# A change to a kernel

A Trainium2 kernel in Tile. Each change is traced through the code before it is run; then its result is given, and at the end why.

## The inputs

From the reference program:

~~~python
D_MODEL = 1024
BATCH = 1
SEQ = 512
DEPTH = 2
A_HEADS = 8
A_HEAD_DIM = 64
IDX_HEADS = 8
IDX_DIM = 64
TOPK_MAX = 256
B_HEADS = 8
Q_RANK = 256
KV_RANK = 128
NOPE_DIM = 64
ROPE_DIM = 32
V_DIM = 64
ROPE_THETA = 10000.0
NUM_BUCKETS = 32
MAX_DISTANCE = 128
D_FF = 2816
CONV_WIDTH = 3
Q_BLOCK = 128
LN_EPS = 1e-5
RMS_EPS = 1e-6
DEEPNORM_ALPHA = (2 * DEPTH) ** 0.25
DEEPNORM_BETA = (8 * DEPTH) ** -0.25
A_WIDTH = A_HEADS * A_HEAD_DIM
B_WIDTH = B_HEADS * V_DIM
SPLIT_SIZES = (A_WIDTH, A_WIDTH, A_WIDTH, IDX_HEADS * IDX_DIM, IDX_DIM, IDX_HEADS,
               Q_RANK, KV_RANK, ROPE_DIM, D_MODEL, D_MODEL)
IN_WIDTH = sum(SPLIT_SIZES)
CHUNK = 64
N_A_LAYERS = DEPTH // 2
N_B_LAYERS = DEPTH - N_A_LAYERS
RET_HEADS = 8
RET_QK_DIM = D_MODEL // RET_HEADS
RET_V_DIM = 2 * RET_QK_DIM
RET_QK_WIDTH = RET_HEADS * RET_QK_DIM
RET_WIDTH = RET_HEADS * RET_V_DIM
RET_IN_WIDTH = 2 * RET_QK_WIDTH + 2 * RET_WIDTH
DIFF_HEADS = 8
DIFF_V_DIM = 2 * DIFF_HEAD_DIM
EPS = 1e-6
def setup_inputs(seed=0):
    out = dict(first_inputs(seed))
    for name, value in second_inputs(seed + 1).items():
        if name != "x":
            out[name + "_2"] = value
    return out
def setup_inputs(seed=0):
    import zlib
    import numpy as np
    out = dict(_drawn_inputs(seed))
    spreads = {}
    factors = {'rel_bias': 8.0,
     'b_ada': 4.835,
     'q_norm_g': 8.0,
     'kv_norm_g': 8.0,
     'conv_b': 8.0,
     'kv_norm_2': 3.154,
     'lam_q2_2': 25.488,
     'lam_k2_2': 200.0,
     'sub_norm_b_2': 119.314,
     'lam_k1_2': 4.104}
    for name, (base, spread) in spreads.items():
        noise = np.random.default_rng([zlib.crc32(name.encode()), seed]).standard_normal(out[name].shape)
        drawn = base * np.exp(spread * noise) if base else spread * noise
        out[name] = jnp.asarray(drawn.astype(out[name].dtype))
    for name, factor in factors.items():
        out[name] = (out[name] * factor).astype(out[name].dtype)
    return out
~~~

## The kernel

This version passes the check below. Parts that the changes do not touch are left out, as marked.

~~~python
import math
from contextlib import ExitStack
import numpy as np
import concourse.bass as bass
import concourse.tile as tile
from concourse import mybir
from concourse._compat import with_exitstack
F32 = mybir.dt.float32
F32R = mybir.dt.float32r
I32 = mybir.dt.int32
BF16 = mybir.dt.bfloat16
AF = mybir.ActivationFunctionType
ALU = mybir.AluOpType
P = 128
S = 512
D = 1024
KD = D // P
NT = S // P
DEPTH = 2
HEADS = 8
D_FF = 2816
NF = D_FF // P
BUCKETS = 32
TOPK = 128
ALPHA = (2 * DEPTH) ** 0.25
LN_EPS = 1e-5
RMS_EPS = 1e-6
RAW, RING = 3, 4
RET = 1.5
LATE, LATE2, END = 0, (1,), True
TOP0, TOP1, FB, FA, HOLD = 3, 1.2, 1, 0.8, 2
NEG = -1e30
TAKEN = -1e38
LAMBDA_INIT = 0.8 - 0.6 * math.exp(-0.3 * (DEPTH - 1))
_VECS = [("c", KD)]
for _l in range(DEPTH):
    _VECS += [(f"b_ada{_l}", 48), (f"ln1_g{_l}", KD), (f"ln1_b{_l}", KD), (f"ln2_g{_l}", KD), (f"ln2_b{_l}", KD),
              (f"qn{_l}", 2), (f"kvn{_l}", 1), (f"cw{_l}", 6 * NF), (f"cb{_l}", 2 * NF)]
_VECS += [("pre0", KD), ("pre1", KD), ("kvnorm", KD), ("sub", 1), ("relb", 16)]
VOFF, _o = {}, 0
for _n, _w in _VECS:
    VOFF[_n] = (_o, _w)
    _o += _w
NV = _o
def _t5_thresholds():
    n = np.arange(0, 512)
    ratio = np.log(np.maximum(n, 1) / 16.0) / math.log(8.0)
    bucket = np.where(n < 16, n, np.minimum(16 + np.floor(ratio * 16 + 1e-9).astype(np.int64), BUCKETS - 1))
    return [int(np.argmax(bucket >= b)) for b in range(BUCKETS)]
def _constants():
    f = np.float32
    out = {}
    out["ident"] = np.eye(P, dtype=f)
    r = np.arange(P)
    tri = np.zeros((P, S), f)
    tri[:, S - P:] = np.where(r[None, :] <= r[:, None], 0.0, NEG)
    out["tri"] = tri
    blk = np.zeros((P, S), f)
    blk[:, S - P:] = np.where(r[None, :] // 64 <= r[:, None] // 64, 0.0, NEG)
    out["blk"] = blk
    thr = _t5_thresholds()
    small = np.zeros((P, 4), f)
    small[:, 0] = [-1e8 if p % BUCKETS == 0 else thr[p % BUCKETS] for p in range(P)]
    half = np.arange(16, dtype=f)
    inv = np.power(f(10000.0), -half * f(2.0 / 32)).astype(f)
    small[:, 1] = inv[r % 16]
    small[:, 2] = np.where((r // 16) % 2 == 0, -1.0, 1.0)
    out["small"] = small
    gam = np.log1p(-np.exp2(-5.0 - np.arange(HEADS)))
    dec = np.zeros((HEADS, P, S))
    e = np.arange(S)[None, :] - r[:, None]
    for h in range(HEADS):
        dec[h] = np.where(e >= 0, np.exp(np.maximum(e, 0) * gam[h]), 0.0) * (P ** -0.5)
    out["decay"] = dec.astype(f)
    pos = np.arange(S, dtype=f)
    ra = np.power(f(10000.0), -np.arange(64, dtype=f) / f(64)).astype(f)
    anga = (pos[None, :] * ra[:, None]).astype(f).astype(np.float64)
    rb = np.power(f(10000.0), -np.arange(32, dtype=f) / f(32)).astype(f)
    angb = (pos[None, :] * rb[:, None]).astype(f).astype(np.float64)
    tabs = [np.concatenate([np.cos(anga)] * 2), np.concatenate([-np.sin(anga), np.sin(anga)]),
            np.concatenate([np.cos(angb)] * 4), np.concatenate([-np.sin(angb), np.sin(angb)] * 2)]
    out["rope2"] = np.stack(tabs).astype(f)
    return out
@with_exitstack
def kernel_body(ctx: ExitStack, tc: tile.TileContext, A: dict, out: bass.AP, upto=99, probe=None):
    nc = tc.nc
    const = ctx.enter_context(tc.tile_pool(name="const", bufs=1))
    wp = ctx.enter_context(tc.tile_pool(name="wp", bufs=RING))
    big = ctx.enter_context(tc.tile_pool(name="big", bufs=8))
    mid = ctx.enter_context(tc.tile_pool(name="mid", bufs=1))
    tiny = ctx.enter_context(tc.tile_pool(name="tiny", bufs=24))
    psum = ctx.enter_context(tc.tile_pool(name="psum", bufs=2, space=bass.MemoryType.PSUM))
    dram = ctx.enter_context(tc.tile_pool(name="dram", bufs=1, space=bass.MemoryType.DRAM))
    count = [0]
    def nm(s):
        count[0] += 1
        return f"{s}_{count[0]}"
    slots = {"t": 14, "l": 5, "pT": 10, "d": 8, "ada": 4, "acc": 2}
    def m_t(shape=(P, S), dt=F32, tag="t"):
        return mid.tile(list(shape), dt, tag=tag, name=nm(tag), bufs=slots[tag])
    def d_t(shape=(P, S), dt=F32):
        return m_t(shape, dt, "d")
    def from_dram(src, n=S, tag="d"):
        t = m_t(tag=tag)
        nc.sync.dma_start(t[:, :n], src)
        return t[:, :n] if n < S else t
    def spill(t, eng=nc.sync):
        d = dram.tile([P, S], F32, name=nm("keep"))
        eng.dma_start(d, t)
        return d
    def b_t(shape=(P, 4, S), dt=F32R):
        return big.tile(list(shape), dt, tag="b", name=nm("b"))
    banks = {"pj": 3, "lg": 2, "tr": 2, "po": 1}
    def ps_t(shape=(P, S), tag="pj"):
        return psum.tile(list(shape), F32, tag=tag, name=nm(tag), bufs=banks[tag])
    def all_banks():
        t = [ps_t(tag=tag) for tag in ("tr", "tr", "pj", "pj", "pj", "lg", "lg", "po")]
        return [t[2 * i:2 * i + 2] for i in range(NT)]
    class Feed:
        def __init__(self):
            self.q, self.due = [], 0.0
        def add(self, *gens):
            self.q += gens
        def tick(self, n=1):
            self.due += n
            while self.due >= 1 and self.q:
                try:
                    next(self.q[0])
                    self.due -= 1
                except StopIteration:
                    self.q.pop(0)
            if not self.q:
                self.due = 0.0
        def until(self, done):
            while not done():
                assert self.q
                self.tick(1 - self.due)
        def flush(self):
            while self.q:
                self.tick(1)
    bg = Feed()
    def s_t(shape):
        return tiny.tile(list(shape), F32, tag="s", name=nm("s"))
    act = nc.scalar.activation
    vts = nc.vector.tensor_scalar
    vtt = nc.vector.tensor_tensor
    stt = nc.vector.scalar_tensor_tensor
    def f(ap):
        return ap.bitcast(F32)
    def split_sb(src, hi, lo):
        act(hi, src, AF.Copy)
        vtt(lo, src, f(hi), op=ALU.subtract)
    def split_new(src, tag="t"):
        n = src.shape[-1]
        hi, lo = m_t(dt=F32R, tag=tag)[:, :n], m_t(dt=F32R, tag=tag)[:, :n]
        split_sb(src, hi, lo)
        return hi, lo
    mark = {}
    late = []
    def run_late():
        if late:
            with tc.issue_after(mark["PE"].ins):
                late.pop(0)()
    def mm3(ps, parts, start=True, stop=True):
        n = 3 * len(parts)
        i = 0
        for a, b in ((0, 2), (0, 3), (1, 2)):
            for p in parts:
                mark["PE"] = nc.tensor.matmul(ps, lhsT=p[a], rhs=p[b], start=start and i == 0,
                                              stop=stop and i == n - 1)
                i += 1
    def wload(src, n=1024, cols=None):
        raw = wp.tile([P, 1024], F32, tag="raw", name=nm("raw"), bufs=RAW)
        nc.sync.dma_start(raw[:, :n], src)
        if cols:
            for q in range(2):
                vtt(raw[:, q * S:(q + 1) * S], raw[:, q * S:(q + 1) * S], cols[q], op=ALU.mult)
        hi = wp.tile([P, 1024], F32R, tag="hi", name=nm("hi"))
        lo = wp.tile([P, 1024], F32R, tag="lo", name=nm("lo"))
        split_sb(raw[:, :n], hi[:, :n], lo[:, :n])
        return hi, lo
    def proj_T(hT, w, n=P):
        ps = ps_t()
        mm3(ps[:n], [(w[0][:, k * n:(k + 1) * n], w[1][:, k * n:(k + 1) * n], hT[0][k // 4][:, k % 4, :],
                      hT[1][k // 4][:, k % 4, :]) for k in range(KD)])
        return ps
    def proj_g(hT, src, done):
        w, ps = wload(src), ps_t()
        for n, (a, b) in enumerate(((0, 0), (0, 1), (1, 0))):
            for k in range(KD):
                nc.tensor.matmul(ps, lhsT=w[a][:, k * P:(k + 1) * P], rhs=hT[b][k // 4][:, k % 4, :],
                                 start=n == 0 and k == 0, stop=n == 2 and k == KD - 1)
            yield
        done(ps)
    def proj_first(hT, srcs, by_k=False):
        ws, pss = [wload(src) for src in srcs], [ps_t() for _ in srcs]
        for g in range(2):
            for w, ps in zip(ws, pss):
                t = slice(0, S) if by_k else slice(g * 256, (g + 1) * 256)
                ks = range(4 * g, 4 * g + 4) if by_k else range(KD)
                mm3(ps[:, t], [(w[0][:, k * P:(k + 1) * P], w[1][:, k * P:(k + 1) * P], hT[0][k // 4][:, k % 4, t],
                                hT[1][k // 4][:, k % 4, t]) for k in ks],
                    start=not by_k or g == 0, stop=not by_k or g == 1)
                if g == 0 and pss.index(ps) in LATE2:
                    run_late()
        return pss
    def cload(name, src, shape, dt=F32):
        t = const.tile(list(shape), dt, tag=name, name=name)
        nc.scalar.dma_start(t, src)
        return t
    ident = cload("ident", A["ident"], [P, P])
    vec = cload("vec", A["vec"], [P, NV])
    small = cload("small", A["small"], [P, 4])
    tri = cload("tri", A["tri"], [P, S])
    def V(name):
        o, w = VOFF[name]
        return vec[:, o:o + w]
    ones_f = const.tile([P, 2], F32, tag="ones_f", name="ones_f")
    nc.vector.memset(ones_f, 1.0)
    ones = const.tile([P, 2], F32R, tag="ones", name="ones")
    nc.vector.tensor_copy(ones, ones_f)
    mhalf = const.tile([P, 4], F32, tag="mhalf", name="mhalf")
    nc.vector.memset(mhalf, -0.5)
    def rows(src, n):
        return bass.AP(tensor=src.tensor, offset=src.offset, ap=[[0, P], [1, n]])
    def rsqrt(var, eps, n, mul=1.0):
        v = s_t([P, 4])
        nc.gpsimd.tensor_scalar(v[:, :n], var, mul, eps, op0=ALU.mult, op1=ALU.add)
        r = s_t([P, 4])
        mark["Pool"] = nc.gpsimd.tensor_tensor(r[:, :n], v[:, :n], mhalf[:, :n], op=ALU.pow)
        return r
    silu_c = const.tile([P, KD], F32, tag="silu_c", name="silu_c")
    act(silu_c, V("c"), AF.Silu)
    mod = {}
    def mod_acc(l, i, out):
        acc = [m_t(tag="acc"), m_t(tag="acc")]
        for k in range(KD):
            src = A["w_ada"][l, k * P:(k + 1) * P, i * D:(i + 1) * D]
            part = [m_t(tag="ada") for q in range(2)]
            for q in range(2):
                nc.sync.dma_start(part[q], src[:, q * S:(q + 1) * S])
            for q in range(2):
                if k == 0:
                    vts(acc[q], part[q], silu_c[:, 0:1], None, op0=ALU.mult)
                else:
                    stt(acc[q], part[q], silu_c[:, k:k + 1], acc[q], op0=ALU.mult, op1=ALU.add)
            yield
        out += [split_new(t) for t in acc]
        yield
        yield
    def col_sums(ps, acc):
        for k in range(ps.shape[1]):
            c = slice((k % 4) * P, (k % 4 + 1) * P)
            for a in range(2):
                nc.tensor.matmul(ps[:, k, :], lhsT=acc[k // 4][a][:, c], rhs=ones, start=a == 0, stop=a == 1)
    def mod_cols(l, i):
        acc = []
        yield from mod_acc(l, i, acc)
        ps = ps_t([P, KD, 2])
        col_sums(ps, acc)
        r = const.tile([P, KD], F32, tag=f"mod{i}", name=nm("mod"))
        vtt(r, ps[:, :, 0], V(f"b_ada{l}")[:, i * KD:(i + 1) * KD], op=ALU.add)
        mod[l, i] = r
    def mod_row(l, i, scale):
        acc = []
        yield from mod_acc(l, i, acc)
        d = dram.tile([1, D], F32, name=nm("row"))
        for q in range(2):
            brow = m_t(tag="ada")
            o = i * D + q * S
            nc.sync.dma_start(brow[0:1, :], A["b_ada"][l:l + 1, o:o + S])
            ps = ps_t()
            for a in range(2):
                nc.tensor.matmul(ps[0:2], lhsT=ones, rhs=acc[q][a], start=a == 0, stop=a == 1)
            g = m_t()
            vtt(g[0:1], ps[0:1], brow[0:1], op=ALU.add)
            vts(g[0:1], g[0:1], scale, None, op0=ALU.mult)
            nc.gpsimd.dma_start(d[0:1, q * S:(q + 1) * S], g[0:1])
        mod[l, i] = d[0]
    def to_T(z, tt, outs):
        for q in range(2):
            ps = ps_t([P, 4, P], "tr")
            for k in range(4):
                nc.tensor.transpose(ps[:, k, :], z[q][:, k * P:(k + 1) * P], ident)
            cols = slice(tt * P, (tt + 1) * P)
            for a, b, hT in outs:
                hf = m_t([P, 4, P], tag="l")
                for k in range(4):
                    c = q * 4 + k
                    act(hf[:, k, :], ps[:, k, :], AF.Identity, scale=a[:, c:c + 1],
                        bias=0.0 if b is None else b[:, c:c + 1])
                split_sb(hf, hT[0][q][:, :, cols], hT[1][q][:, :, cols])
    def new_hT():
        return [b_t(), b_t()], [b_t(), b_t()]
    def position_tables():
        pI = m_t(dt=I32)
        nc.sync.dma_start(pI, rows(A["positions"], S))
        pf = m_t()
        nc.vector.tensor_copy(pf, pI)
        rI = m_t(dt=I32)
        vtt(rI, pI, pI[:, 0:1].to_broadcast([P, S]), op=ALU.subtract)
        rel = m_t()
        nc.vector.tensor_copy(rel, rI)
        ang = m_t()
        vts(ang, pf, small[:, 1:2], None, op0=ALU.mult)
        tabs = []
        big_ = 12582912.0
        c1, c2 = 6.28125, float(np.float32(0.00193500518798828125))
        c3 = float(np.float32(2 * math.pi - c1 - c2))
        for turn, add in ((0.25, math.pi / 2), (0.0, 0.0)):
            k = m_t()
            vts(k, ang, 1.0 / (2 * math.pi), turn, op0=ALU.mult, op1=ALU.add)
            vts(k, k, big_, None, op0=ALU.add)
            vts(k, k, -big_, None, op0=ALU.add)
            r = m_t()
            stt(r, k, -c1, ang, op0=ALU.mult, op1=ALU.add)
            stt(r, k, -c2, r, op0=ALU.mult, op1=ALU.add)
            stt(r, k, -c3, r, op0=ALU.mult, op1=ALU.add)
            vts(r, r, add, 3.1415925, op0=ALU.add, op1=ALU.min)
            vts(r, r, -3.1415925, None, op0=ALU.max)
            t = const.tile([P, S], F32, tag=f"rope{len(tabs)}", name=f"rope{len(tabs)}")
            act(t, r, AF.Sin)
            tabs.append(t)
        vts(tabs[1], tabs[1], small[:, 2:3], None, op0=ALU.mult)
        return rel, tabs[0], tabs[1]
    bias_d = dram.tile([HEADS, S, S], F32, name="bias_d")
    def rel_bias(rel):
        rb = V("relb")
        dl = s_t([P, 8])
        vtt(dl, rb[:, 0:8], rb[:, 8:16], op=ALU.subtract)
        vts(dl, dl, 8.0, None, op0=ALU.mult)
        dh, dr = [s_t([P, 8]).bitcast(F32R) for _ in range(2)]
        nc.vector.tensor_copy(dh, dl)
        vtt(dr, dl, f(dh), op=ALU.subtract)
        tabs = [m_t([P, 4, P], F32R) for _ in range(2)]
        zero = m_t([P, 4, P], tag="ada")
        nc.vector.memset(zero, 0.0)
        for t, d in zip(tabs, (dh, dr)):
            nc.vector.tensor_copy(t, zero)
            for g in range(4):
                for q in range(4):
                    c = g * 32 + q * 8
# ... lines 343 to 347 left out
        for s in range(S // 16):
            n = (s // 8 + 1) * P
            ps = ps_t(tag="lg")
            for g in range(4):
                m = m_t(dt=F32R, tag="pT")
# ... lines 353 to 361 left out
            yield
    def softmax_rows(ps, mask, n, scale, l=None):
        l = m_t(tag="l") if l is None else l
        mx = s_t([P, 1])
        nc.vector.tensor_tensor_reduce(l[:, :n], ps[:, :n], mask, scale=-scale, scalar=3e38, op0=ALU.add,
                                       op1=ALU.min, accum_out=mx)
        sm = s_t([P, 1])
        act(l[:, :n], l[:, :n], AF.Exp, bias=mx, scale=-1.0, accum_out=sm)
        return l, sm
    def recip(x):
        r = s_t([P, 1])
        nc.vector.reciprocal(r, x)
        return r
    def new_pT(g):
        return [[m_t([P, 2, 256], F32R, "pT") for _ in range(2)] for _ in range(g + 1)]
    def p_to_T(p, i, pT):
        ps = ps_t([P, 4, P], "tr")
        for j in range(i + 1):
            nc.tensor.transpose(ps[:, j, :], p[:, j * P:(j + 1) * P], ident)
        c = slice((i % 2) * P, (i % 2 + 1) * P)
        for g in range(i // 2 + 1):
            m = min(2, i + 1 - 2 * g)
            hi, lo = [t[:, :m, c] for t in pT[g]]
            src = ps[:, 2 * g:2 * g + m, :]
            act(hi, src, AF.Copy)
            vtt(lo, src, f(hi), op=ALU.subtract)
    def attend(prep, vst, mask, scale, y, tick):
        units = [(h, i) for h in range(HEADS) for i in range(NT)]
        qk, soft, pT, po, masks = {0: prep(0)}, {}, {}, {}, {}
        for n in range(-2, len(units) + 6):
            if 0 <= n + 2 < len(units):
                masks[n + 2] = mask(*units[n + 2])
            if 0 <= n < len(units):
# ... lines 395 to 399 left out
                c = slice(i * P, w)
                ps = ps_t(tag="lg")
                mm3(ps[:, :w], [(q[0][:, c], q[1][:, c], k[0][:, :w], k[1][:, :w])])
                m = masks.pop(n)
                p, sm = softmax_rows(ps, m[0], w, scale, m[1])
                act(p[:, :w], p[:, :w], AF.Copy, scale=recip(sm))
                soft[n] = p
            if 0 <= n - 3 < len(units):
# ... lines 408 to 411 left out
            if 0 <= n - 5 < len(units) and units[n - 5][1] % 2:
                h, i = units[n - 5]
                g = i // 2
                if g == 0:
                    po[h] = ps_t(tag="po")
                w = pT.pop((h, g))
                for st in range(2 * g + 2):
                    o = P if st == 2 * g + 1 else 0
                    for a in range(2):
                        nc.tensor.matmul(po[h][:, g * 256 + o:(g + 1) * 256], lhsT=vst[h // 4][:, st, h % 4, :, :],
                                         rhs=w[st // 2][a][:, st % 2, o:], start=st == 0 and a == 0,
                                         stop=st == 2 * g + 1 and a == 1)
                if g == 1:
                    if h % 2 == 0:
                        y[h // 2] = m_t()
                    t = m_t(tag="l")
                    act(t[0:64], po[h][64:128], AF.Copy)
                    vtt(y[h // 2][(h % 2) * 64:(h % 2) * 64 + 64], po[h][0:64], t[0:64], op=ALU.add)
            if n >= 0:
                tick()
    def v_stack(vst, ps, tt):
        for g in range(2):
            src = ps[:, g * 256:(g + 1) * 256].rearrange("p (h d) -> p h d", h=4)
            act(vst[g][:, tt, :, 0, :], src, AF.Copy)
            vtt(vst[g][:, tt, :, 1, :], src, f(vst[g][:, tt, :, 0, :]), op=ALU.subtract)
    def new_vst():
        return [b_t([P, 4, 4, 2, 64]) for _ in range(2)]
    def mixer(l, hT, tabs):
# ... lines 440 to 451 left out
        def iq_split(j):
            psi = ps_iq[j] if j < 2 else proj_T(hT, wload(A["w_in"][l, 4 + j]))
            iq = m_t(dt=F32R), m_t(dt=F32R)
            act(iq[0], psi, AF.Copy)
            vtt(iq[1], psi, f(iq[0]), op=ALU.subtract)
            iqs[j] = iq
        iq_split(0)
        iq_split(1)
        psw = ps_t([P, NT, 32], "tr")
        for tt in range(NT):
            nc.tensor.transpose(psw[:, tt, :], ms[64:96, tt * P:(tt + 1) * P], ident[64:96, 64:96])
        iw = const.tile([P, NT, 8], F32, tag="iw", name=nm("iw"))
# ... lines 464 to 480 left out
        def norm_T(psl, gname, width, tick):
# ... lines 482 to 489 left out
            for i, r in enumerate(raw):
                ps = ps_t([P, NT, P], "tr")
                for tt in range(NT):
                    nc.tensor.transpose(ps[:, tt, :], r[:, tt * P:(tt + 1) * P], ident)
# ... lines 494 to 506 left out
            for i, o in enumerate(rT):
                for tt in range(NT):
                    vts(o[:, tt, :], o[:, tt, :], rs[:, tt:tt + 1], None, op0=ALU.mult)
                ps = ps_t([P, NT, P], "tr")
                for tt in range(NT):
                    nc.tensor.transpose(ps[:, tt, :], o[:, tt, :], ident)
                g = V(gname)[:, i:i + 1]
                nf = m_t([P, NT, P])
                act(nf, ps, AF.Copy, scale=g)
                hi, lo = d_t(dt=F32R), d_t(dt=F32R)
                split_sb(nf.rearrange("p a b -> p (a b)"), hi, lo)
# ... lines 518 to 524 left out
        for j in range(4):
# ... lines 526 to 529 left out
            for h in (2 * j, 2 * j + 1):
                hr = slice((h % 2) * 64, (h % 2) * 64 + 64)
                for i in range(1, NT):
                    n = (i + 1) * P
                    c = slice(i * P, n)
                    ps = ps_t(tag="lg")
                    mm3(ps[:, :n], [(iq[0][hr, c], iq[1][hr, c], ik[0][hr, :n], ik[1][hr, :n])])
                    r = m_t(tag="l")
                    act(r[:, :n], ps[:, :n], AF.Relu, scale=0.125)
                    if h == 0:
                        vts(sc[i][:, :n], r[:, :n], iw[:, i, 0:1], None, op0=ALU.mult)
                    else:
                        stt(sc[i][:, :n], r[:, :n], iw[:, i, h:h + 1], sc[i][:, :n], op0=ALU.mult, op1=ALU.add)
            if j == 0:
                kr = rope_key()
        sel = [tri[:, S - P:]]
        for i in range(1, NT):
            sel.append(const.tile([P, (i + 1) * P], BF16, tag=f"sel{i}", name=nm("sel")))
# ... lines 548 to 564 left out
        def gate(j, a, out):
            def done(ps):
                th = m_t()
                act(th, ps, AF.Tanh, scale=0.5)
                out[j] = spill(th)
            return proj_g(hT, A["w_in"][l, 20 + 2 * j + a], done)
# ... lines 571 to 574 left out
        def tick_t():
            top.tick(TOP0)
            feed.tick(3)
            bg.tick(1)
        if probe:
            probe("@norm", None)
        w = wload(A["w_in"][l, 1])
        psk = proj_T(hT, w)
        psq = []
        for c in (2, 3):
            bg.tick(2)
            top.tick(TOP0 / 2)
            w = wload(A["w_in"][l, c])
            psq.append(proj_T(hT, w))
        ckv = norm_T([psk], f"kvn{l}", 128, tick_t)[0]
        cq = norm_T(psq, f"qn{l}", 256, tick_t)
# ... lines 591 to 598 left out
        yb = {}
        wv = wload(A["w_uv"][l], S)
        vst = new_vst()
        for tt in range(NT):
# ... lines 603 to 605 left out
            v_stack(vst, ps, tt)
        wr = [wload(A["w_uqr"][l, a], S) for a in range(2)]
        qr = []
        for g in range(2):
# ... lines 610 to 621 left out
        def prep_b(h):
            j, o = divmod(h, 2)
            if o == 0:
                w = split_new(from_dram(A["w_nope"][l, j], 384))
                for b in range(2):
                    ps = ps_t()
                    if b:
                        mm3(ps, [(w[0][:, (a + 1) * P:(a + 2) * P], w[1][:, (a + 1) * P:(a + 2) * P], cq[a][0], cq[a][1])
                                 for a in range(2)])
                    else:
                        mm3(ps, [(w[0][:, :P], w[1][:, :P], ckv[0], ckv[1])])
                    t = m_t()
# ... lines 634 to 647 left out
        def va():
            vsa.extend(new_vst())
            for g in range(2):
                pv = [ps_t([P, 2, 256]) for _ in range(2)]
                ws = [wload(A["w_in"][l, 16 + 2 * g + kk]) for kk in range(2)]
                for tt in range(NT):
                    c = slice(tt * P, (tt + 1) * P)
# ... lines 655 to 664 left out
        def qk_a(j):
            qka[j] = []
            for a in range(2):
                def done(ps):
                    t = m_t(dt=F32R), m_t(dt=F32R)
                    act(t[0], ps, AF.Copy)
                    vtt(t[1], ps, f(t[0]), op=ALU.subtract)
                    qka[j].append(t)
                yield from proj_g(hT, A["w_in"][l, 8 + 2 * j + a], done)
        feed.add(*[gate(j, 1, tb) for j in range(KD - HOLD)], va(), qk_a(0))
        def tick_b():
            feed.tick(FB)
            top.tick(TOP1)
# ... lines 678 to 684 left out
        def branch(a, y, done):
            hi, lo = b_t(), b_t()
            for j in range(4):
                split_sb(y[j], hi[:, j, :], lo[:, j, :])
            for jj in range(4):
                w = wload(A["w_branch"][l, a, jj])
                for j in range(2):
                    ps = ps_t()
                    mm3(ps, [(w[0][:, (j * 4 + k) * P:(j * 4 + k + 1) * P], w[1][:, (j * 4 + k) * P:(j * 4 + k + 1) * P],
                              hi[:, k, :], lo[:, k, :]) for k in range(4)])
                    done(2 * jj + j, ps)
                    yield
        ya = {}
        mb = {}
        def done_b(j, ps):
            th = from_dram(tb[j], tag="t")
            stt(th, th, 1.0, ps, op0=ALU.add, op1=ALU.mult)
            mb[j] = spill(th)
        feed.add(qk_a(1), qk_a(2), qk_a(3), *[gate(j, 1, tb) for j in range(KD - HOLD, KD)], branch(1, yb, done_b))
        bg.add(mod_row(l, 2, 0.5), mod_cols(l, 3), mod_cols(l, 4))
        def prep_a(h):
            j, o = divmod(h, 2)
            feed.until(lambda: len(qka.get(j, [])) == 2)
            hr = slice(o * 64, o * 64 + 64)
            return [(t[0][hr], t[1][hr]) for t in qka[j]]
        def mask_a(h, i):
            n = (i + 1) * P
            b = d_t()[:, :n]
            nc.scalar.dma_start(b, bias_d[h, i * P:n, :n])
            nc.gpsimd.tensor_tensor(b[:, :n], b[:, :n], sel[i], op=ALU.add)
            return b[:, :n], b
        def tick_a():
            feed.tick(FA)
            bg.tick(1)
# ... lines 719 to 727 left out
        def done_a(j, ps):
            th, m = from_dram(ta[j]), from_dram(mb[j])
            stt(th, th, 1.0, ps, op0=ALU.add, op1=ALU.mult)
            vtt(th, th, m, op=ALU.add)
            split_sb(th, merged[j // 4 * 2][:, j % 4, :], merged[j // 4 * 2 + 1][:, j % 4, :])
# ... lines 733 to 735 left out
    def bcast_row(src, tag="d"):
        return [from_dram(rows(src[q * S:(q + 1) * S], S), tag=tag) for q in range(2)]
    def residual(xo, y):
        r = []
        for q in range(2):
            x, t = from_dram(xo[q]), m_t()
            stt(t, x, ALPHA, y[q], op0=ALU.mult, op1=ALU.add)
            r.append(t)
        return r
    def mean_rstd(x, eps=LN_EPS):
        st = s_t([P, 2, 6])
        for q in range(2):
            nc.vector.bn_stats(st[:, q, :], x[q])
        mv = s_t([P, 2])
        nc.vector.bn_aggr(mv, st)
        return mv[:, 0:1], rsqrt(mv[:, 1:2], eps, 1)[:, 0:1]
    def layer_norm(x):
        mu, r = mean_rstd(x)
        nm_ = s_t([P, 1])
        mark["Pool"] = nc.gpsimd.tensor_scalar(nm_, mu, r, -1.0, op0=ALU.mult, op1=ALU.mult)
        act(x[0], x[0], AF.Identity, scale=r, bias=nm_)
        vts(x[1], x[1], mu, r, op0=ALU.subtract, op1=ALU.mult)
    def gain_shift(z, gB, bB, eng):
        for q in range(2):
            eng.tensor_tensor(z[q], z[q], gB[q], op=ALU.mult)
            eng.tensor_tensor(z[q], z[q], bB[q], op=ALU.add)
    def keep_all(zs, g, b, new):
        gB, bB, after = bcast_row(g), bcast_row(b), mark["Pool"]
        for tt in range(NT):
            with tc.issue_after(after.ins):
                gain_shift(zs[tt], gB, bB, nc.gpsimd)
            yield
            new[tt] = [spill(t, nc.gpsimd) for t in zs[tt]]
            yield
    def affine(l, which, sh, sc):
        g, b = V(f"{which}_g{l}"), V(f"{which}_b{l}")
        a = const.tile([P, KD], F32, tag="aff_a", name=nm("aff_a"), bufs=2)
        c = const.tile([P, KD], F32, tag="aff_b", name=nm("aff_b"), bufs=2)
        stt(a, sc, 1.0, g, op0=ALU.add, op1=ALU.mult)
        stt(c, sc, 1.0, b, op0=ALU.add, op1=ALU.mult)
        vtt(c, c, sh, op=ALU.add)
        return a, c
    def out_proj(lhs, src, nk, consume, cols=None, tail=4):
        pss = all_banks()
        def go_(k, x, w, tt):
            c = slice(tt * P, (tt + 1) * P)
            for n, (a, b) in enumerate(((0, 0), (0, 1), (1, 0))):
                for q in range(2):
                    mark["PE"] = nc.tensor.matmul(pss[tt][q], lhsT=x[a][:, c], rhs=w[b][:, q * S:(q + 1) * S],
                                                  start=k == 0 and n == 0, stop=k == nk - 1 and n == 2)
        for k in range(nk - tail):
            w, x = wload(src(k), cols=cols), lhs(k)
            for tt in range(NT):
                go_(k, x, w, tt)
        ops = [(k, lhs(k), wload(src(k), cols=cols)) for k in range(nk - tail, nk)]
        for tt in range(NT):
            for n, (k, x, w) in enumerate(ops):
                go_(k, x, w, tt)
                if n == LATE and tt > 1:
                    run_late()
            consume(tt, pss[tt])
        if END and len(late) > 1:
            run_late()
    def rms_scale(z, x):
        ss = s_t([P, 2])
        for q in range(2):
            act(m_t(), x[q], AF.Square, accum_out=ss[:, q:q + 1])
        tot = s_t([P, 1])
        vtt(tot, ss[:, 0:1], ss[:, 1:2], op=ALU.add)
        r = rsqrt(tot, RMS_EPS, 1, mul=1.0 / D)
        act(z[0], x[0], AF.Copy, scale=r[:, 0:1])
        vts(z[1], x[1], r[:, 0:1], None, op0=ALU.mult)
    xr = [[A["x"][tt * P:(tt + 1) * P, q * S:(q + 1) * S] for q in range(2)] for tt in range(NT)]
# ... lines 809 to 818 left out
    for tt in range(NT):
        for q in range(2):
            ps = ps_t([P, 4, P], "tr")
            for k in range(4):
                c = q * S + k * P
# ... lines 824 to 827 left out
    for q in range(2):
        acc = wp.tile([P, 2, S], F32, tag="hi", name=nm("acc"))
        for kk in range(4):
            t = b_t([P, 2, 2, S], F32)
            for j in range(2):
# ... lines 833 to 835 left out
                if k == 0:
                    vts(acc, t[:, j], silu_c[:, 0:1], None, op0=ALU.mult)
                else:
                    stt(acc, t[:, j], silu_c[:, k:k + 1], acc, op0=ALU.mult, op1=ALU.add)
        w0.append(acc)
    ab = []
    for q in range(2):
        hi = wp.tile([P, 2, S], F32R, tag="hi", name=nm("acc_hi"))
        lo = wp.tile([P, 2, S], F32R, tag="lo", name=nm("acc_lo"))
        split_sb(w0[q], hi, lo)
        ps = ps_t([P, 8, 2])
        col_sums(ps, [(hi[:, i, :], lo[:, i, :]) for i in range(2)])
        t = const.tile([P, 2, 4], F32, tag=f"ab{q}", name=nm("ab"))
        for i in range(2):
            vtt(t[:, i, :], ps[:, 4 * i:4 * i + 4, 0], V("b_ada0")[:, i * KD + 4 * q:i * KD + 4 * q + 4], op=ALU.add)
        vts(t[:, 1, :], t[:, 1, :], 1.0, None, op0=ALU.add)
        ab.append(t)
    hT = new_hT()
    for q in range(2):
        for k in range(4):
            x = xT[q][:, k, :]
            if k % 2:
                act(x, x, AF.Identity, scale=ab[q][:, 1, k:k + 1], bias=ab[q][:, 0, k:k + 1])
            else:
                vts(x, x, ab[q][:, 1, k:k + 1], ab[q][:, 0, k:k + 1], op0=ALU.mult, op1=ALU.add)
            split_sb(x, hT[0][q][:, k, :], hT[1][q][:, k, :])
    if probe:
        probe("hT", f(hT[0][0][:, 0, :]))
        probe("cosr", cosr)
        probe("sinr", sinr)
    if upto <= 0:
        return
    for l in range(DEPTH):
        merged, gT = mixer(l, hT, (cosr, sinr))
        if probe:
            probe(f"merged{l}", f(merged[0][0]))
        if upto <= 1:
            return
        if probe:
            probe("@wout", None)
        sh2, sc2 = mod[l, 3], mod[l, 4]
        a, b = affine(l, "ln1", sh2, sc2)
        new, zs = [None] * NT, []
        hT = new_hT()
        def mixed(tt, ps):
            z = residual(xr[tt], ps)
            layer_norm(z)
            late.append(lambda: to_T(z, tt, [(a, b, hT)]))
            zs.append(z)
        out_proj(lambda k: merged[k], lambda k: A["w_out"][l, k * P:(k + 1) * P], KD, mixed, cols=gT)
        xr = new
        bg.add(keep_all(zs, A["ln_rows"][l, 0], A["ln_rows"][l, 1], new))
        aT = [t[:, k, :] for t in [b_t(dt=F32) for _ in range(4)] for k in range(4)] + [m_t() for _ in range(NF - 16)]
        cw, cb = V(f"cw{l}"), V(f"cb{l}")
        bg.add(mod_row(l, 5, 1.0))
        if l + 1 < DEPTH:
            bg.add(mod_cols(l + 1, 0), mod_cols(l + 1, 1))
        if probe:
            probe("@up", None)
        first = proj_first(hT, [A["w_up"][l, c] for c in range(3)])
        for j in range(NF):
            uu = []
            for a_ in range(2):
                bg.tick()
                c = 2 * j + a_
                ps = first[c] if c < 3 else proj_T(hT, wload(A["w_up"][l, c]))
                u = m_t(tag="l")
                act(u, ps, AF.Identity, scale=cw[:, 3 * c + 2:3 * c + 3], bias=cb[:, c:c + 1])
                for d in (1, 2):
                    stt(u[:, d:], ps[:, :S - d], cw[:, 3 * c + 2 - d:3 * c + 3 - d], u[:, d:], op0=ALU.mult,
                        op1=ALU.add)
                uu.append(u)
            act(uu[0], uu[0], AF.Silu)
            vtt(aT[j], uu[0], uu[1], op=ALU.mult)
        if probe:
            probe(f"aT{l}", aT[0])
        bg.flush()
        g2 = mod[l, 5]
        if l + 1 < DEPTH:
            sh1, sc1 = mod[l + 1, 0], mod[l + 1, 1]
        if probe:
            probe("@down", None)
        last = l + 1 == DEPTH
        if not last:
            a, b = affine(l, "ln2", sh1, sc1)
        gT = bcast_row(g2)
        if last:
            gB, bB = bcast_row(A["ln_rows"][l, 2], "t"), bcast_row(A["ln_rows"][l, 3], "t")
        new, zs = [None] * NT, []
        hT = new_hT()
        def fed(tt, ps):
            z = residual(xr[tt], ps)
            if not last:
                layer_norm(z)
                late.append(lambda: to_T(z, tt, [(a, b, hT)]))
                zs.append(z)
            else:
                mu, r = mean_rstd(z)
                y = [m_t(), m_t()]
                nm_ = s_t([P, 1])
                nc.gpsimd.tensor_scalar(nm_, mu, r, -1.0, op0=ALU.mult, op1=ALU.mult)
                act(z[1], z[1], AF.Identity, scale=r, bias=nm_)
                nc.gpsimd.tensor_tensor(z[1], z[1], gB[1], op=ALU.mult)
                stt(z[0], z[0], mu, gB[0], op0=ALU.subtract, op1=ALU.mult)
                nc.gpsimd.tensor_tensor(z[1], z[1], bB[1], op=ALU.add)
                stt(z[0], z[0], r, bB[0], op0=ALU.mult, op1=ALU.add)
                rms_scale(y, z)
                to_T(y, tt, [(V("pre0"), None, hT)])
                new[tt] = [spill(t) for t in z]
        out_proj(lambda k: split_new(aT[k], "pT"), lambda k: A["w_down"][l, k * P:(k + 1) * P], NF, fed,
                 cols=gT)
        xr = new
        if not last:
            bg.add(keep_all(zs, A["ln_rows"][l, 2], A["ln_rows"][l, 3], new))
        if upto <= 2 + l:
            return
    def rope_split(ps, cos, sin, half):
        t1, t2 = m_t(tag="acc"), m_t(tag="ada")
        vtt(t1, ps, cos, op=ALU.mult)
        for o in range(0, P, 2 * half):
            vtt(t2[o:o + half], ps[o + half:o + 2 * half], sin[o:o + half], op=ALU.mult)
            vtt(t2[o + half:o + 2 * half], ps[o:o + half], sin[o + half:o + 2 * half], op=ALU.mult)
        vtt(t1, t1, t2, op=ALU.add)
        hi, lo = m_t(dt=F32R), m_t(dt=F32R)
        split_sb(t1, hi, lo)
        return hi, lo
    cos2 = [const.tile([P, S], F32, tag=f"rope{i}", name=nm("rope2")) for i in range(2)]
# ... lines 963 to 967 left out
    def prep_r(h):
        qk = []
        def done(ps):
            qk.append(rope_split(ps, cos2[0], cos2[1], 64))
        if h == 0:
            for ps in proj_first(hT, [A["w_in_a"][h, a] for a in range(2)]):
                done(ps)
        else:
            for a in range(2):
                yield from proj_g(hT, A["w_in_a"][h, a], done)
        vh = [(m_t([P, 2, 256], F32R, "pT"), m_t([P, 2, 256], F32R, "pT")) for _ in range(2)]
        sg = [m_t([P, 2, 256]) for _ in range(2)]
        for which in range(2):
            pv = [ps_t([P, 2, 256]) for _ in range(2)]
            ws = [wload(A["w_in_a"][h, 2 + 2 * which + kk]) for kk in range(2)]
            for tt in range(NT):
                c = slice(tt * P, (tt + 1) * P)
# ... lines 985 to 988 left out
                if tt % 2:
                    g = tt // 2
                    if which == 0:
                        act(vh[g][0], pv[g], AF.Copy)
                        vtt(vh[g][1], pv[g], f(vh[g][0]), op=ALU.subtract)
                    else:
                        act(sg[g], pv[g], AF.Silu)
                yield
        ready[h] = qk, vh, sg
    def scores_r(qk, dec, sT):
        for j in range(NT):
            n = S - j * P
            ps = ps_t(tag="lg")
            c = slice(j * P, (j + 1) * P)
            mm3(ps[:, :n], [(qk[1][0][:, c], qk[1][1][:, c], qk[0][0][:, j * P:], qk[0][1][:, j * P:])])
            t = m_t(tag="l")
            vtt(t[:, :n], ps[:, :n], dec[:, :n], op=ALU.mult)
            split_sb(t[:, :n], sT[0][:, j, j * P:], sT[1][:, j, j * P:])
            yield
    def values_r(sT, vh, po, mv):
        for i in range(NT):
            c = slice(i * P, (i + 1) * P)
            o = po[i // 2][:, i % 2, :]
            mm3(o, [(sT[0][:, j, c], sT[1][:, j, c], vh[j // 2][0][:, j % 2, :], vh[j // 2][1][:, j % 2, :])
                    for j in range(i + 1)])
            st = s_t([P, 6])
            nc.vector.bn_stats(st, o)
            nc.vector.bn_aggr(mv[:, i, :], st)
            yield
    def finish_r(po, mv, sg):
        r = rsqrt(mv[:, :, 1], RMS_EPS, 4)
        ts = []
        for g in range(2):
            t = m_t([P, 2, 256])
            for i in (2 * g, 2 * g + 1):
                vts(t[:, i % 2, :], po[g][:, i % 2, :], mv[:, i, 0:1], r[:, i:i + 1], op0=ALU.subtract, op1=ALU.mult)
            vtt(t, t, sg[g], op=ALU.mult)
            ts.append(t)
        yield
        yield
        pst = [ps_t(tag="tr"), ps_t(tag="tr")]
        for g in range(2):
            for i in (2 * g, 2 * g + 1):
# ... lines 1032 to 1034 left out
            t = m_t(tag="l")
            act(t, pst[e], AF.Copy)
            goT.append(spill(t))
    feed, tail = Feed(), Feed()
    feed.add(*[prep_r(h) for h in range(HEADS)])
    for h in range(HEADS):
        feed.until(lambda: h in ready)
        qk, vh, sg = ready.pop(h)
        dec = from_dram(A["decay"][h])
        sT = b_t(), b_t()
        for _ in scores_r(qk, dec, sT):
            feed.tick(RET)
            tail.tick(1)
        tail.flush()
        po, mv = [ps_t([P, 2, 256], t) for t in ("po", "lg")], s_t([P, NT, 2])
        for _ in values_r(sT, vh, po, mv):
            feed.tick(RET)
        tail.add(finish_r(po, mv, sg))
    tail.flush()
    if probe:
        probe("go0", goT[0])
    def normed_out(lhs, src, nk, post, done):
        pB = bcast_row(post)
        def consume(tt, ps):
            ss = s_t([P, 2])
            for q in range(2):
                act(m_t(), ps[q], AF.Square, accum_out=ss[:, q:q + 1])
            tot = s_t([P, 1])
            vtt(tot, ss[:, 0:1], ss[:, 1:2], op=ALU.add)
            r = rsqrt(tot, RMS_EPS, 1, mul=1.0 / D)
            z = []
            for q in range(2):
                t, x = m_t(), from_dram(xr[tt][q])
                stt(t, ps[q], r[:, 0:1], pB[q], op0=ALU.mult, op1=ALU.mult)
                vtt(t, t, x, op=ALU.add)
                z.append(t)
            done(tt, z)
        out_proj(lhs, src, nk, consume)
    if probe:
        probe("@outa", None)
    hk, hq = new_hT(), new_hT()
    new, ys = [None] * NT, []
    def between(tt, z):
        y = [m_t(), m_t()]
        rms_scale(y, z)
        to_T(y, tt, [(V("kvnorm"), None, hk)])
        new[tt] = [spill(t) for t in z]
        ys.append(y)
    normed_out(lambda k: split_new(from_dram(goT[k]), "pT"), lambda k: A["w_out_a"][k * P:(k + 1) * P], 16,
               A["post"][0], between)
    for tt in range(NT):
        to_T(ys[tt], tt, [(V("pre1"), None, hq)])
    xr = new
    if probe:
        probe("x3", xr[0][0])
    if upto <= 4:
        return
    if probe:
        probe("@diff", None)
    cos3 = [const.tile([P, S], F32, tag=f"rope{i}", name=nm("rope3")) for i in range(2)]
    for i in range(2):
        nc.sync.dma_start(cos3[i], A["rope2"][2 + i])
    blk = const.tile([P, S], F32, tag="tri", name="blk")
    nc.sync.dma_start(blk, A["blk"])
    lamb = m_t([P, 4, 64])
    nc.sync.dma_start(lamb.rearrange("p a d -> p (a d)"), rows(A["lam"], 256))
    pr = m_t([P, 2, 64])
    vtt(pr, lamb[:, 0::2, :], lamb[:, 1::2, :], op=ALU.mult)
    sm = s_t([P, 2])
    nc.vector.tensor_reduce(sm, pr, axis=mybir.AxisListType.X, op=ALU.add)
    ex = s_t([P, 2])
    act(ex, sm, AF.Exp)
    nlam = const.tile([P, 1], F32, tag="lam", name="nlam")
    stt(nlam, ex[:, 1:2], -LAMBDA_INIT, ex[:, 0:1], op0=ALU.add, op1=ALU.subtract)
    subg = const.tile([P, 1], F32, tag="subg", name="subg")
    vts(subg, V("sub"), 0.5 * (1.0 - LAMBDA_INIT), None, op0=ALU.mult)
    go, ready = {}, {}
    def prep_d(h):
        k, q, gt, v = [], [], m_t(), []
        vT = m_t(tag="acc")
        if h == 0:
            pss = proj_first(hk, [A["w_b"][0, a] for a in range(2)])
            k.extend(rope_split(pss[0], cos3[0], cos3[1], 32))
            act(vT, pss[1], AF.Copy)
        else:
            yield from proj_g(hk, A["w_b"][h, 0], lambda ps: k.extend(rope_split(ps, cos3[0], cos3[1], 32)))
            yield from proj_g(hk, A["w_b"][h, 1], lambda ps: act(vT, ps, AF.Copy))
        ps = ps_t([P, NT, P], "tr")
        for tt in range(NT):
            nc.tensor.transpose(ps[:, tt, :], vT[:, tt * P:(tt + 1) * P], ident)
        for g in range(2):
            t = m_t([P, 2, 2, P], F32R)
            act(t[:, :, 0, :], ps[:, 2 * g:2 * g + 2, :], AF.Copy)
            vtt(t[:, :, 1, :], ps[:, 2 * g:2 * g + 2, :], f(t[:, :, 0, :]), op=ALU.subtract)
            v.append(t)
        yield from proj_g(hq, A["w_b"][h, 2], lambda ps: q.extend(rope_split(ps, cos3[0], cos3[1], 32)))
        def gate(ps):
            act(gt, ps, AF.Tanh, scale=0.5)
            stt(gt, gt, 1.0, ps, op0=ALU.add, op1=ALU.mult)
        yield from proj_g(hq, A["w_b"][h, 3], gate)
        ready[h] = k, q, v, gt
    def rows_d(h, i):
        k, q, _, _ = ready[h]
# ... lines 1138 to 1140 left out
        for a in range(2):
            hr = slice(a * 64, a * 64 + 64)
            ps = ps_t(tag="lg")
            mm3(ps[:, :n], [(q[0][hr, c], q[1][hr, c], k[0][hr, :n], k[1][hr, :n])])
            pp.append(softmax_rows(ps, blk[:, S - n:], n, 0.125))
# ... lines 1146 to 1151 left out
    def values_d(h, g, w):
        v, o, ss = ready[h][2], state[h][1], state[h][2]
        ps = ps_t([P, 2, 2, P], "po")
        for i in (2 * g, 2 * g + 1):
            for j in range(i + 1):
# ... lines 1157 to 1164 left out
    def finish_d(h):
        gt = ready.pop(h)[3]
        r0, o, ss = state.pop(h)
        vtt(ss, ss, r0, op=ALU.mult)
        vtt(ss, ss, r0, op=ALU.mult)
        r = rsqrt(ss, RMS_EPS, NT, mul=1.0 / P)
        vtt(r, r, r0, op=ALU.mult)
        for i in range(NT):
            vts(o[:, i, :], o[:, i, :], r[:, i:i + 1], None, op0=ALU.mult)
        yield
        ps = ps_t([P, NT, P], "tr")
        for i in range(NT):
            nc.tensor.transpose(ps[:, i, :], o[:, i, :], ident)
# ... lines 1178 to 1206 left out
    def store(tt, z):
        for q in range(2):
            nc.sync.dma_start(out[tt * P:(tt + 1) * P, q * S:(q + 1) * S], z[q])
# ... lines 1210 to 1212 left out
_IN_W = [512, 512, 512, 512, 64, 8, 256, 128, 32, D, D]
def _cols(w, cols):
    w = w[:, cols]
    return np.ascontiguousarray(w.reshape(-1, P, w.shape[1]).transpose(1, 0, 2).reshape(P, -1))
def _layout(x):
# ... lines 1218 to 1249 left out
    for l in range(DEPTH):
        t = []
        for j in range(NF):
            for b in (0, D_FF):
                t.append(_cols(x["w_up"][l], b + np.arange(j * P, (j + 1) * P)))
        up.append(np.stack(t))
    a["w_up"] = np.stack(up)
    for n in ("w_ada", "b_ada", "w_out", "w_down"):
        a[n] = x[n]
# ... lines 1259 to 1278 left out
    def col(v):
        return np.ascontiguousarray(v.reshape(-1, P).T)
    vec = {"c": col(x["c"][0])}
    for l in range(DEPTH):
# ... lines 1283 to 1288 left out
        vec[f"cb{l}"] = np.stack([x["conv_b"][l][t] for t in order], axis=1)
    vec["pre0"], vec["pre1"] = col(x["pre_norm_2"][0]), col(x["pre_norm_2"][1])
    vec["kvnorm"], vec["sub"] = col(x["kv_norm_2"]), col(x["sub_norm_b_2"][0])
    rb = x["rel_bias"]
    vec["relb"] = np.tile(np.concatenate([rb, np.concatenate([np.zeros((1, HEADS), rb.dtype), rb[:-1]])], axis=1),
# ... lines 1294 to 1297 left out
def kernel(**inputs):
# ... lines 1299 to 1304 left out
    for name, a in laid.items():
        arrays[f"in_{name}_dram"] = a
        aps[name] = nc.dram_tensor(f"in_{name}_dram", a.shape, mybir.dt.from_np(a.dtype), kind="ExternalInput").ap()
    out = nc.dram_tensor("out_0_dram", (S, D), F32, kind="ExternalOutput").ap()
# ... lines 1309 to 1313 left out
~~~

## The check

Each version is built for the chip and then run in the instruction-level simulator with its race detector on. The run must end, and the outputs must be finite and agree with the reference within bounds. A version can fail by a data race, a semaphore race, a deadlock, NaN or inf, wrong values, a read of memory that it has not written, or a refusal by the build. The simulator fills memory that was never written with NaN and refuses most reads of bytes that still belong to an earlier tile. Tile gives a tile its slot at its first write; tiles of one tag take their slots in the order in which the code first writes them, while other ready work may be reordered; a deadlock over slots is found when the kernel is built. The race detector takes semaphore waits and drains, with what follows from them, as order. Queue order serves between TensorE's matmuls and transposes, except in the row-tile case below; on another engine it does not order a compute instruction's write after an earlier compute instruction's read, whatever the distance. It also counts as data races, when nothing orders them, two engines on one PSUM bank and 32-partition quadrant, reads included; two matmuls from different row tiles of one tiling mode into one bank and quadrant; and two Pool instructions in which different Q7 cores both read or both write the same 16 partitions, the cores being counted from each operand's start partition. A wait on an engine's compute instruction covers its earlier compute instructions. Most reads of SBUF or PSUM bytes last written under another tensor's name are refused, padding included.

## Change 1, to the kernel above

~~~diff
--- before.py
+++ after.py
@@ -27,7 +27,7 @@
 RMS_EPS = 1e-6
 RAW, RING = 3, 4
 RET = 1.5
-LATE, LATE2, END = 0, (1,), True
+LATE, LATE2, END = -1, (0,), True
 TOP0, TOP1, FB, FA, HOLD = 3, 1.2, 1, 0.8, 2
 NEG = -1e30
 TAKEN = -1e38
~~~

### Trace

1. The diff has one hunk. `LATE` goes 0 → -1, which touches `if n == LATE and tt > 1` in `out_proj`. `LATE2` goes (1,) → (0,), which touches `pss.index(ps) in LATE2` in `proj_first`. `END` is unchanged. Affected are the `late` queue, the `to_T` closures in it, the z tiles (tag t, 14 slots) they read and the hT tiles (tag b) they write.

2. Old pops, layer 0 `w_out`: `mixed` appends m0..m3. With n = 0, tt=2 pops m0 and tt=3 pops m1. `END` finds two queued and pops m2. `proj_first` pops m3 after weight 1's first half. Four in, four out.

3. New pops: `enumerate(ops)` gives n = 0..3, so `n == -1` never holds. `END` makes a single test, `if END and len(late) > 1: run_late()`, and pops m0 only. `proj_first` pops m1 after ps index 0 at g=0. m2 and m3 stay queued.

4. Are the hT columns written before they are read? `proj_first`, g=0, first weight reads `t = slice(0, 256)`, which is row blocks 0 and 1. Only m0 has been traced, so columns 128:256 have no writer yet. At g=1, columns 256:512 have none either. No dependence can be drawn to a later write, so a simulated run would read bytes this hT never wrote. That is a fault on every schedule, but only once a build exists.

5. What becomes of the leftovers? `fed` in layer 0 appends f0..f3: m2,m3,f0..f3. `END` pops m2. The closure looks up `a`, `b`, `hT` when called, so it writes the new hT from an old z. The mixer's early projection lines are left out; the passing count in step 2, which leaves f3 over, implies one pop there, of m3. f0..f3 then remain.

6. Layer 1 `w_out` appends four more: f0..f3,m0..m3. `END` pops f0, and the `w_up` `proj_first` pops f1. Remaining: f2,f3,m0,m1,m2,m3. The next possible pop is `END` of the `w_down` `out_proj`, inside `tc.issue_after(mark["PE"].ins)`, hence behind its last matmul.

7. Do the held z tiles fit? `residual` makes each z as two `m_t()` tiles of tag t. Five of the six queued closures hold 10 of the 14 slots, since each release depends on every traced accessor, the later `to_T` included; the sixth, the last m3, is never popped, so its `to_T` is never traced. `keep_all` spilling the z of those five does not end their life.

8. In the same stretch `[m_t() for _ in range(NF - 16)]` gives aT[16..21], six more t tiles, first written by `vtt(aT[j], ...)`. 10 + 6 = 16 against 14. `mod_row(l, 5, 1.0)` also wants four t tiles from `split_new` plus `g`.

9. Could aT[16] and aT[17] be released early, so that four slots suffice? Their release is the split into pT for k=16 and 17. pT has 10 slots, five pairs, so those splits need earlier down matmuls to retire. Those matmuls write `all_banks()`, whose three pj tiles come after the pj tiles of every `proj_T` of the up loop. With aT[20] unwritten, its two u tiles stay in tag l (5 slots); the next pair fills four, and the loop ends at j = 21. Its pj banks are then passed on, the down matmuls start, and k=16 and 17 are split, so aT[20] and aT[21] get their slots. A cycle closes later, in `fed`: gB and bB take four t slots beside the 10, the z of `residual` waits for a t slot, the held z wait for the `to_T` popped at `END`, and that waits for a tr bank which `residual` has yet to read.

10. Layer 0 for comparison: m2 and m3 hold four slots, aT takes six, and one `mod_cols` split at tick 37 takes four more when only about three aT are written, so 11. Down: 8 fed tiles plus 4 held make 12. No cycle there.

11. The layer 1 mixer runs with f0..f3 holding 8 t slots. `iq_split(0)`, `iq_split(1)`, `yb` and `qk_a` share the other six. This may already deadlock, but norm_T, prep_b and other lines that decide the peak are left out. Step 9 does not need it.

12. Ranking: the missing hT columns are certain in a run but need a simulator. The slot cycle over tag t is met while the build schedules layer 1, at the latest at its feed-forward, from printed lines. Stale z into the new hT would be a later wrong value. Forecast: the build reports a deadlock; should its slot release prove looser, the unwritten read comes next.

Verdict before the run: it deadlocks (chance of passing: 2 in 100).

### Result

The version deadlocked.

~~~text
DeadlockException: Deadlock detected!
Tile rope2_3651_16302 (needed by I-16304, InstDMACopy from kernel.py::964) is waiting for a slot of tag 'rope0' of pool 'const' (bufs=1); all of that tag's slots are held by rope0_112.
Tile rope2_3652_16303 (needed by I-16305, InstDMACopy from kernel.py::964) is waiting for a slot of tag 'rope1' of pool 'const' (bufs=1); all of that tag's slots are held by rope1_124.
Tile blk_20754 (needed by I-20755, InstDMACopy from kernel.py::1098) is waiting for a slot of tag 'tri' of pool 'const' (bufs=1); all of that tag's slots are held by tri_81.
Tile ada_2751_11758 (needed by I-11760, InstDMACopy from kernel.py::241) is waiting for a slot of tag 'ada' of pool 'mid' (bufs=4); all of that tag's slots are held by ada_2733_11704, ada_2736_11713, ada_2741_11724, ada_2742_11725.
Tile acc_2739_11722 (needed by I-11728, InstTensorScalarPtr from kernel.py::244) is waiting for a slot of tag 'acc' of pool 'mid' (bufs=2); all of that tag's slots are held by acc_2614_11291, acc_2615_11292.
Tile t_1968_8799 (needed by I-8826, InstTensorScalarPtr from kernel.py::540) is waiting for a slot of tag 't' of pool 'mid' (bufs=14); all of that tag's slots are held by t_1895_8384, t_1897_8388, t_1904_8429, t_1906_8433, t_1913_8474, t_1915_8478, t_1922_8519, t_1924_8523, t_1956_8767, t_1957_8768, t_1958_8773, t_1961_8779, t_1962_8780, t_1967_8798.
Tile l_2002_8926 (needed by I-8927, InstActivation from kernel.py::538) is waiting for a slot of tag 'l' of pool 'mid' (bufs=5); all of that tag's slots are held by l_1975_8824, l_1977_8831, l_1981_8845, l_1983_8852, l_2000_8919.
Tile lg_2005_8936 (needed by I-8937, InstMatmult from kernel.py::169) is waiting for a slot of tag 'lg' of pool 'psum' (bufs=2); all of that tag's slots are held by lg_2001_8922, lg_2003_8929.
[cut]
~~~

## Trying a fix

Steps 3, 5 and 11 found this fault. Of the 14 holders that `t_1968` waits on at line 540, eight, `t_1895` to `t_1924`, fit z of f0..f3. With `LATE` = -1, `END` must pop until one closure remains for `proj_first`. The message is cut.

~~~diff
--- before.py
+++ after.py
@@ -795,5 +795,5 @@
                     run_late()
             consume(tt, pss[tt])
-        if END and len(late) > 1:
+        while END and len(late) > 1:
             run_late()
     def rms_scale(z, x):
~~~

Each four closures now give three pops at `END` and one after ps index 0, so the z tiles and hT columns are settled before their slots or bytes are needed. Row block 3 is written before g=1 reads it. The `tr` banks free once `consume` has read them. The risk is a left-out early projection that reads all columns in its first half, or slot pressure from later transposes; both look small against the restored count. Chance of passing: 90 in 100.

The patched version passed the check.

The pass confirms that draining to one closure at `END` closes the slot wait with `LATE` = -1 and `LATE2` = (0,) kept; it was not run on a chip. The patch cures the fault and adds no wait beyond the pops. The `to_T` of the first two row blocks stays behind the last matmul of `out_proj`, an overlap that the change itself gave up. The mixer's pop rests on left-out lines. The printed code shows no other place to mend.

## Why change 1 failed

The rule, from the message and the check: a tile waits while all its tag's slots are held, and a queued `to_T` that is traced later keeps its z tiles of tag t held until it has run. Before the change, the pops at tt=2 and tt=3, one at `END` and one in `proj_first` answered each four appended closures, so no closure crossed a mixer.

On a chip. The build stops while the instructions are being ordered, so no program exists and nothing reaches a chip.

The trace in hindsight. The forecast was right. Steps 3 and 5, with the release rule of step 7, account for the deadlock in the message, and they hold. The place differs: step 9 builds its cycle in `fed` of layer 1's feed-forward, while the message stops in layer 1's mixer. Step 11 had named that stretch and the eight slots and left it open; the result settles it. Step 9's own cycle was not run.

Steps 5 and 11 rest on left-out mixer lines. Step 4's unwritten hT columns were not run either. The patched version lacks that fault: at layer 0's `w_up`, three pops at `END` and one in `proj_first` after weight 0's first half write all four column blocks before their first reads.

To carry over. When a change moves or drops pops from a queue of deferred closures, count appends and pops across every loop trip, and charge each leftover closure's tiles to their tag's slots in all code traced before it runs.
